# A change to a kernel

A Trainium2 kernel in Tile for eight cores. Each change is traced through the code before it is run; then its result is given, and at the end why.

## The inputs

From the reference program:

~~~python
D_MODEL = 1024
BATCH = 1
SEQ = 1024
DEPTH = 1
HEAD_DIM = 64
QBLK = 128
RMS_EPS = 1e-6
NEG = -1e30
FORCE = 1e30
A_HEADS = 4
A_QK = HEAD_DIM // 2
A_V = HEAD_DIM
B_HEADS = 4
B_KV = 2
B_WINDOW = 128
C_HEADS = 8
C_KV = 2
CMP_LEN = 32
CMP_STRIDE = 16
CMP_HID = 128
SLC_LEN = 64
SLC_TOPN = 8
SLC_QBLK = 64
C_WINDOW = 512
A_W = A_HEADS * A_V
B_W = B_HEADS * HEAD_DIM
C_W = C_HEADS * HEAD_DIM
D_MIX = A_W + B_W + C_W
KV_B = B_KV * HEAD_DIM
KV_C = C_KV * HEAD_DIM
N_GATES = 3 * C_HEADS
SPLIT_SIZES = (A_W, A_W, A_W, A_W, B_W, KV_B, KV_B, B_W, C_W, KV_C, KV_C, KV_C, KV_C, KV_C, KV_C, N_GATES, C_W)
IN_COLS = 4 * A_W + 2 * B_W + 2 * KV_B + 2 * C_W + 6 * KV_C + N_GATES
kernel_name = 'hybrid_diffattn_swa_nsa_parallel_heads'
_drawn_inputs = setup_float32
def setup_float32(seed: int = 0) -> dict:
    key = jax.random.key(0)
    ks = jax.random.split(key, 17)
    f32 = jnp.float32
    nrm = lambda k, shape, sc: jax.random.normal(k, shape, dtype=f32) * sc
    return {
        'x': nrm(ks[0], (BATCH, SEQ, D_MODEL), 1.0),
        'norm_w': 1.0 + nrm(ks[1], (DEPTH, D_MODEL), 0.02),
        'w_in': nrm(ks[2], (DEPTH, D_MODEL, IN_COLS), D_MODEL ** -0.5),
        'w_out': nrm(ks[3], (DEPTH, D_MIX, D_MODEL), D_MIX ** -0.5),
        'diff_lq1': nrm(ks[4], (DEPTH, A_QK), 0.1),
        'diff_lk1': nrm(ks[5], (DEPTH, A_QK), 0.1),
        'diff_lq2': nrm(ks[6], (DEPTH, A_QK), 0.1),
        'diff_lk2': nrm(ks[7], (DEPTH, A_QK), 0.1),
        'diff_subln': 1.0 + nrm(ks[8], (DEPTH, A_V), 0.02),
        'sinks': nrm(ks[9], (DEPTH, B_HEADS), 1.0),
        'cmp_pe_k': nrm(ks[10], (DEPTH, CMP_LEN, HEAD_DIM), 0.1),
        'cmp_pe_v': nrm(ks[11], (DEPTH, CMP_LEN, HEAD_DIM), 0.1),
        'cmp_wk1': nrm(ks[12], (DEPTH, CMP_LEN * HEAD_DIM, CMP_HID), (CMP_LEN * HEAD_DIM) ** -0.5),
        'cmp_wk2': nrm(ks[13], (DEPTH, CMP_HID, HEAD_DIM), CMP_HID ** -0.5),
        'cmp_wv1': nrm(ks[14], (DEPTH, CMP_LEN * HEAD_DIM, CMP_HID), (CMP_LEN * HEAD_DIM) ** -0.5),
        'cmp_wv2': nrm(ks[15], (DEPTH, CMP_HID, HEAD_DIM), CMP_HID ** -0.5),
        'final_norm': 1.0 + nrm(ks[16], (D_MODEL,), 0.02),
    }
def setup_float32(seed=0):
    import zlib
    import numpy as np
    out = dict(_drawn_inputs(seed))
    spreads = {}
    factors = {'norm_w': 4.959,
     'diff_lq1': 4.69,
     'diff_lk1': 5.856,
     'diff_lq2': 8.0,
     'diff_lk2': 8.0,
     'diff_subln': 8.0,
     'sinks': 8.0,
     'cmp_pe_k': 8.0,
     'cmp_pe_v': 4.816,
     'cmp_wk1': 3.094,
     'cmp_wk2': 3.08,
     'final_norm': 2.86}
    for name, (base, spread) in spreads.items():
        noise = np.random.default_rng([zlib.crc32(name.encode()), seed]).standard_normal(out[name].shape)
        drawn = base * np.exp(spread * noise) if base else spread * noise
        out[name] = jnp.asarray(drawn.astype(out[name].dtype))
    for name, factor in factors.items():
        out[name] = (out[name] * factor).astype(out[name].dtype)
    return out
def setup_inputs():
    return {k: jnp.asarray(v).astype(jnp.bfloat16) for k, v in setup_float32(0).items()}
~~~

## The kernel

This version passes the check below. Parts that the changes do not touch are left out, as marked.

~~~python
import numpy as np
from concourse import mybir
import concourse.bass as bass
AF = mybir.ActivationFunctionType
ALU = mybir.AluOpType
AX = mybir.AxisListType
bf16 = mybir.dt.bfloat16
f16 = mybir.dt.float16
f32 = mybir.dt.float32
ALL = [list(range(8))]
BIG = 60000.0
def input_shard_spec():
# ... lines 13 to 15 left out
def _const_masks():
# ... lines 17 to 19 left out
    tri1 = BIG * (f > p)
    tri2 = BIG * (p > f)
    edge1 = BIG * (f <= p)
    edge2 = BIG * (p <= f)
    stair = BIG * ((f - 56) > np.floor((p - 31) / 16.0))
    return np.concatenate([ident, -BIG * ident, tri1, edge1, tri2, edge2, stair], 1).astype(np.float16)
def _const_cmaskT():
    n = np.arange(128)[:, None]
    t = np.arange(1024)[None, :]
    return (BIG * ((16 * n + 31 > t) & (n < 64))).astype(np.float16)
def _const_k():
    t = np.arange(1024)
    out = np.zeros((8, 4, 33, 1024), np.float32)
    for c in range(8):
# ... lines 34 to 36 left out
        out[c, 2, t // 64, t] = -BIG
        tb = np.arange(640) + 512 * (c % 2) - 128
        out[c, 3, 16, :640] = np.where(tb >= 0, _slope(4, c // 2) * tb, -BIG)
# ... lines 40 to 66 left out
VB, GL = 128, 193
F3 = 196
def kernel(tc, ins, outs):
# ... lines 70 to 78 left out
    tm4 = nc.tensor.snap((tpid % 2) * 4)
# ... lines 80 to 84 left out
    with tc.sbuf_pool(name="sb", bufs=1) as sp, tc.sbuf_pool(name="pp", bufs=20) as ppool, \
# ... lines 86 to 93 left out
        dma(out=xk[:], in_=x[0, bass.ds(pid * 128, 128), :])
# ... lines 95 to 102 left out
            dma(out=t[:, :, 0:hi - lo], in_=wv_[:, :, lo:hi])
            return t
        kall = sp.tile([128, 4, 1024], f16, name="kall")
        qall = sp.tile([128, 4, 1024], f16, name="qall")
# ... lines 107 to 112 stand in the diff
        ckv = ck_d[bass.ds(pid, 1)].rearrange("o r i t -> (o r) i t")
        wqc0 = wload(1792, 2048)
        dma(out=kall[64:97, :, :], in_=ckv)
        wqc1 = wload(2048, 2304)
# ... lines 117 to 131 left out
        dma(out=kC[64:97, :], in_=ckc_d[bass.ds(pid, 1), :, :].rearrange("o r t -> (o r) t"))
        held["d"].append(dma(out=wc1[:, 1], in_=ins["cmp_wv1"][0].rearrange("(l p) h -> p l h", p=128)))
        xo = sp.tile([128, 1024], bf16, name="xo")
        cfs = sp.tile([128, 68], f32, name="cfs")
        cforce, sinkp = cfs[:, 0:64], cfs[:, 64:68]
        dma(out=cfs[:], in_=cfs_d[bass.ds(pid, 1), :, :].rearrange("o p b -> (o p) b"))
        sinkb = sp.tile([128, 1], bf16, name="sinkb")
        dma(out=sinkb[:], in_=ins["sinks"][0:1, bass.ds(half, 1)].partition_broadcast(128))
# ... lines 140 to 142 left out
        def xload(b):
            dma(out=xo[16 * b:16 * b + 16, :], in_=x[0, bass.ds(pid * 16 + 128 * b, 16), :])
# ... lines 145 to 149 left out
        lq = sp.tile([128, 4, 32], bf16, name="lq")
# ... lines 151 to 153 left out
        for k in range(0, 8, 4):
            for i, (lo, n, off) in enumerate(((0, 256, 768), (256, 256, 1536), (512, 512, 3096))):
                gload(k, lo, n, off)
                if k == 0 and i < 2:
                    for m in range(2):
                        dma(out=lq[:, 2 * i + m, :], in_=ins[lqn[2 * i + m]][0, :].partition_broadcast(128))
# ... lines 160 to 172 left out
        with tc.manual_schedule(engines={ET.PE, ET.DVE, ET.Activation, ET.Pool}):
            eps = sp.tile([128, 1], f32, name="eps")
            nc.vector.memset(eps[:], 1e-6)
            warm = sp.tile([128, 1], f32, name="warm")
            nc.scalar.activation(warm[:], eps[:], AF.Sqrt)
            mhalf = sp.tile([128, 4], f32, name="mhalf")
            nc.gpsimd.memset(mhalf[:], -0.5)
            snd1 = sp.tile([128, 8, F1], f16, name="snd1")
            nc.gpsimd.memset(snd1[64:128, :, 0:128], 0.0)
            nc.gpsimd.memset(snd1[:, :, VA + 64:F1], 1.0)
            snd2 = sp.tile([128, 8, F2], f16, name="snd2")
            nc.gpsimd.memset(snd2[64:128, :, 256:384], 0.0)
            nc.gpsimd.memset(snd2[:, :, VS:F2].rearrange("p s (a d) -> p s a d", d=65)[:, :, :, 64:65], 1.0)
            snd3 = sp.tile([128, 8, F3], f16, name="snd3")
            nc.gpsimd.memset(snd3[:, :, VB + 64:VB + 65], 1.0)
            land1 = sp.tile([128, 8, F1], f16, name="land1")
# ... lines 189 to 195 stand in the diff
            nc.gpsimd.memset(kC[0:64, :], 0.0)
            oab = sp.tile([128, 8, 128], f16, name="oab")
            nc.gpsimd.memset(oab[:, :, 64:128], 0.0)
            VC = sp.tile([128, 65], f16, name="VC")
            nc.gpsimd.memset(VC[:], 0.0)
            nc.gpsimd.memset(VC[0:64, 64:65], 1.0)
            identb = sp.tile([32, 32], bf16, name="identb")
            nc.vector.tensor_copy(identb[:], ident[0:32, 0:32])
# ... lines 204 to 209 left out
            def norm_steps(xin, i, dst):
                st = {}
                def a():
                    junk = sp.tile([128, 1024], bf16, name="junk")
                    nc.scalar.activation(junk[:], xin, AF.Square, scale=1.0 / 32, accum_out=ss[:, i:i + 1])
                def b():
                    if i == 0:
                        nc.scalar.activation(rs[:, i:i + 1], ss[:, i:i + 1], AF.Sqrt, bias=eps[:, 0:1])
                        nc.vector.reciprocal(rs[:, i:i + 1], rs[:, i:i + 1])
                        nc.scalar.activation(warm[:], ss[:, i:i + 1], AF.Exp)
                    else:
                        nc.gpsimd.tensor_scalar(out=rs[:, i:i + 1], in0=ss[:, i:i + 1], scalar1=1e-6, scalar2=None, op0=ALU.add)
                        nc.gpsimd.tensor_tensor(out=rs[:, i:i + 1], in0=rs[:, i:i + 1], in1=mhalf[:, 0:1], op=ALU.pow)
                def c():
                    st["xn"] = sp.tile([128, 1024], f16, name="xn")
                    nc.vector.tensor_scalar(out=st["xn"][:], in0=xin, scalar1=rs[:, i:i + 1], scalar2=None, op0=ALU.mult)
                def d(g):
                    T = p1.tile([128, 4, 128], f16, name="s1")
                    for k in range(4):
                        nc.tensor.transpose(T[:, k, :], st["xn"][:, (4 * g + k) * 128:(4 * g + k + 1) * 128], ident)
                    if g == 0:
                        nc.vector.tensor_tensor(out=dst[:, 0:4, :], in0=T[:],
                                                in1=nwf[:, 0:4].unsqueeze(2).broadcast_to([128, 4, 128]), op=ALU.mult)
                    else:
                        for k in range(4):
                            nc.scalar.mul(dst[:, 4 + k, :], T[:, k, :], nwf[:, 4 + k:5 + k])
                return [a, b, c, lambda: d(0), lambda: d(1)]
            xkT = sp.tile([128, 8, 128], f16, name="xkT")
            for f in norm_steps(xk[:], 0, xkT):
# ... lines 239 to 243 left out
                for k in range(8):
                    nc.tensor.matmul(ps, lhsT=xkT[:, k, :], rhs=wt[:, k, lo:hi], start=(k == 0), stop=(k == 7))
            def share(snd, dst, stream):
                with tc.collective(replica_groups=ALL, shared_outs=[dst], sems=1, stream=stream) as cc:
# ... lines 248 to 255 stand in the diff
                    return len(self.kb[j]) == self.wb + 1 and self.kb[j][0] == k
                def p1(self):
                    self.nm2 = sm.tile([128, 2, 4], f32, name="nm2")
                    self.two = []
                    pieces = []
                    for j in range(self.n):
                        ks = self.kb[j]
                        if len(ks) > 4:
                            self.two.append(j)
                            pieces.append((j, 1, ks[:len(ks) - 4]))
                            ks = ks[len(ks) - 4:]
                        pieces.append((j, 0, ks))
# ... lines 268 to 276 left out
                    def step(es):
                        S = p1.tile([128, 512], f32, name="s1")
                        o = 0
                        runs = []
# ... lines 281 to 288 stand in the diff
                                nc.tensor.matmul(S[:, o + (w_ - 1) * 128:o + w_ * 128], lhsT=negI, rhs=tri1, start=False, stop=True,
                                                 skip_group_check=True)
                            r = runs[-1] if runs else None
                            if r and r[2] == part and r[3] == w_ and r[1] + r[4] == j:
                                r[4] += 1
                            else:
                                runs.append([o, j, part, w_, 1])
                            o += w_ * 128
                        for o, j, part, w_, m in runs:
                            nc.vector.tensor_reduce(out=self.nm2[:, part, j:j + m],
                                                    in_=S[:, o:o + m * w_ * 128].rearrange("p (a c) -> p a c", a=m),
                                                    axis=AX.X, op=ALU.max, negate=True)
                    return [lambda es=es: step(es) for es in banks]
                def m1(self):
                    nm = self.nm2[:, 0, 0:self.n]
                    if self.two:
                        a, b = self.two[0], self.two[-1] + 1
                        nc.vector.tensor_tensor(out=self.nm2[:, 0, a:b], in0=self.nm2[:, 0, a:b], in1=self.nm2[:, 1, a:b], op=ALU.min)
# ... lines 307 to 313 stand in the diff
                    blocks = {}
                    for j in range(self.n):
                        for k in self.kb[j]:
# ... lines 317 to 326 left out
                    def step(es):
                        S = p2.tile([128, 512], f32, name="s2")
                        p = ppool.tile([128, 512], bf16, name="P")
                        o = 0
# ... lines 331 to 337 stand in the diff
                                    nc.tensor.matmul(S[:, o + i * 128:o + i * 128 + 128], lhsT=negI, rhs=tri2, start=False, stop=True,
                                                     skip_group_check=True)
                                if self.edge(j, k):
                                    nc.tensor.matmul(S[:, o + i * 128:o + i * 128 + 128], lhsT=negI, rhs=edge2, start=False, stop=True,
# ... lines 342 to 344 left out
                        nc.scalar.activation(p[:, 0:o], S[:, 0:o], AF.Exp)
                    return [lambda es=es: step(es) for es in banks]
                def pv(self):
                    def step(j):
                        if j == 0:
                            self.acc = pacc.tile([128, 4, 65], f32, name="acc")
                        for k in self.kb[j]:
                            nc.tensor.matmul(self.acc[:, j, :], lhsT=self.P[j, k], rhs=self.V(k),
                                             start=(k == self.kb[j][0]), stop=(k == self.kb[j][-1]))
                    return [lambda j=j: step(j) for j in range(self.n)] + [lambda: self.out(self)]
            def mrow(nm16, q, qbs):
                R = p2.tile([128, 512], f32, name="s2")
                n = len(qbs)
                for j in range(n):
                    nc.tensor.matmul(R[96:97, j * 128:(j + 1) * 128], lhsT=nm16[:, j:j + 1], rhs=ident, start=True, stop=True)
                nc.scalar.copy(q[96:97, qbs[0] * 128:(qbs[0] + n) * 128], R[96:97, 0:n * 128])
            def spread(lst, lo, hi):
                n = len(lst)
                return [(lo + (hi - lo) * (i + 0.5) / n, f) for i, f in enumerate(lst)]
            def run(*groups):
                for _, f in sorted([e for g in groups for e in g], key=lambda e: e[0]):
                    f()
            def stage(cur=None, nxt=None, prev=None, *extra):
                groups = list(extra)
                if cur:
                    groups.append(spread(cur.p2(), 0.0, 0.97))
                if nxt:
                    groups.append(spread(nxt.p1(), 0.0, 0.72))
                    groups.append([(0.74, nxt.m1), (0.86, nxt.m2)])
                if prev:
                    groups.append(spread(prev.pv(), 0.1, 1.0))
                run(*groups)
            gates = land3[:, 1:9, GL:GL + 3]
            oc = sp.tile([128, 8, 64], f32, name="oc")
            och = sp.tile([128, 8, 64], f16, name="och")
            def out_A(u):
                g = slice(u.qbs[0], u.qbs[0] + 4)
                rl = sm.tile([128, 4], f32, name="rl")
                nc.vector.reciprocal(rl[:], u.acc[:, :, 64])
                nc.vector.tensor_tensor(out=oab[:, g, 0:64], in0=u.acc[:, :, 0:64],
                                        in1=rl[:].unsqueeze(2).broadcast_to([128, 4, 64]), op=ALU.mult)
            nsink = sp.tile([128, 4], f32, name="nsink")
# ... lines 387 to 397 stand in the diff
                nc.vector.tensor_tensor(out=oab[:, bass.ds(vm4, 4), 64:128], in0=u.acc[:, :, 0:64],
                                        in1=rl[:].unsqueeze(2).broadcast_to([128, 4, 64]), op=ALU.mult)
            def c_out(acc, qbs, gi, mode, guard=False):
                n = len(qbs)
# ... lines 402 to 408 left out
                nc.vector.tensor_tensor(out=r, in0=r, in1=gates[:, qbs[0]:qbs[0] + n, gi], op=ALU.mult)
                if n == 4:
                    c = slice(qbs[0], qbs[0] + 4)
                    tmp = oc[:, c, :] if mode == "first" else sm.tile([128, 4, 64], f32, name="ct")[:]
                    nc.vector.tensor_tensor(out=tmp, in0=acc[:, :, 0:64], in1=r.unsqueeze(2).broadcast_to([128, 4, 64]), op=ALU.mult)
                    if mode != "first":
                        nc.gpsimd.tensor_tensor(out=(och if mode == "last" else oc)[:, c, :], in0=oc[:, c, :], in1=tmp, op=ALU.add)
                    return
                for j, b in enumerate(qbs):
                    nc.vector.scalar_tensor_tensor(out=(och if mode == "last" else oc)[:, b, :], in0=acc[:, j, 0:64],
                                                   scalar=rl[:, j:j + 1], in1=oc[:, b, :], op0=ALU.mult, op1=ALU.add)
            def vland(t, off):
                return lambda k: t[:, k, off:off + 65]
            def keys(qbs, wb):
                return [list(range(max(0, b - wb), b + 1)) for b in qbs]
            def unit_A(qbs):
                return Unit(kA, qA, qbs, keys(qbs, 8), 8, vland(land1, VA), out_A)
            def unit_W(qbs, mode):
                return Unit(kW, qW, qbs, keys(qbs, 4), 4, vland(land2, VW), lambda u: c_out(u.acc, qbs, 2, mode))
# ... lines 428 to 434 stand in the diff
                def a():
                    mrow(mc[g], qW, qbs)
# ... lines 437 to 443 stand in the diff
                def d():
                    st["acc"] = pacc.tile([128, 4, 65], f32, name="acc")
                    for j in range(4):
                        nc.tensor.matmul(st["acc"][:, j, :], lhsT=st["p"][:, j * 128:(j + 1) * 128], rhs=VC[:], start=True, stop=True)
                def e():
                    c_out(st["acc"], qbs, 0, mode, guard=True)
                return [a, b, d, e]
            XK = sp.tile([128, 1056], f16, name="XK")
            XV = sp.tile([128, 1056], f16, name="XV")
# ... lines 453 to 456 left out
            def compress_steps(i, t):
                def a():
                    nc.vector.tensor_copy(t[0:64, 16:1040].rearrange("p (r t) -> p r t", r=8), land2[64 * i:64 * i + 64, :, 0:128])
                    nc.vector.tensor_copy(t[64:128, 16:1039], t[0:64, 17:1040])
                def b():
                    peT = p2.tile([128, 16], bf16, name="s2")
                    nc.tensor.transpose(peT[:], pe[:, i, :], identb[0:16, 0:16])
                    nc.scalar.copy(t[:, 0:16:2], peT[:, 0:8])
                    nc.scalar.copy(t[:, 1040:1056:2], peT[:, 8:16])
                def c():
                    ps = p2.tile([128, 65], f32, name="s2")
                    for l in range(16):
                        o = slice(0, 64) if l < 8 else slice(1, 65)
                        base = 2 * l if l < 8 else 16 + 2 * l
                        nc.tensor.matmul(ps[:, o], lhsT=wc1[:, i, l, :], rhs=t[:, base:base + 1009:16],
                                         start=(l == 0), stop=True, skip_group_check=True)
                    nc.vector.tensor_copy(hb[:, i:i + 1], ps[:, 0:1])
                    nc.vector.tensor_tensor(out=hb[:, i:i + 1], in0=hb[:, i:i + 1], in1=ps[:, 64:65], op=ALU.add)
                    nc.vector.tensor_scalar(out=z[:, i, 0:63], in0=ps[:, 1:64], scalar1=hb[:, i:i + 1], scalar2=None, op0=ALU.add)
                    nc.scalar.activation(u_[:, i, 0:63], z[:, i, 0:63], AF.Tanh, scale=0.5)
                def d():
                    nc.vector.scalar_tensor_tensor(out=h1[:, i, 0:63], in0=u_[:, i, 0:63], scalar=1.0, in1=z[:, i, 0:63],
                                                   op0=ALU.add, op1=ALU.mult)
                def e():
                    if i == 0:
                        kcp = p2.tile([64, 63], f32, name="s2")
                        nc.tensor.matmul(kcp[:], lhsT=wc2[:, 0:64], rhs=h1[:, 0, 0:63], start=True, stop=True)
                        nc.vector.tensor_scalar(out=kC[0:64, 0:63], in0=kcp[:], scalar1=0.5, scalar2=None, op0=ALU.mult)
                    else:
                        vcp = p2.tile([64, 64], f32, name="s2")
                        nc.tensor.matmul(vcp[0:63, :], lhsT=h1[:, 1, 0:63], rhs=wc2[:, 64:128], start=True, stop=True)
                        nc.vector.tensor_scalar(out=VC[0:63, 0:64], in0=vcp[0:63, :], scalar1=0.5, scalar2=None, op0=ALU.mult)
# ... lines 489 to 497 left out
            def imp_steps():
                st = {}
                def scores(g):
                    SC = p1.tile([128, 4, 64], f32, name="s1")
                    for j in range(4):
                        b = 4 * g + j
                        nc.tensor.matmul(SC[:, j, :], lhsT=qW[0:96, b * 128:(b + 1) * 128], rhs=kC[0:96, 0:64], start=True, stop=False)
                        nc.tensor.matmul(SC[:, j, :], lhsT=negI, rhs=stair[:, 56 - 8 * b:120 - 8 * b], start=False, stop=True)
                    nc.vector.tensor_reduce(out=nmc[:, 4 * g:4 * g + 4], in_=SC[:], axis=AX.X, op=ALU.max, negate=True)
                    if g:
                        nc.vector.tensor_tensor(out=E[:], in0=SC[:], in1=nmc[:, 4:8].unsqueeze(2).broadcast_to([128, 4, 64]), op=ALU.add)
                        nc.scalar.activation(E[:], E[:], AF.Exp)
                    nc.vector.tensor_scalar(out=mc[g][:], in0=nmc[:, 4 * g:4 * g + 4], scalar1=1.0 / 64, scalar2=BIG, op0=ALU.mult, op1=ALU.min)
                def c():
                    nc.vector.tensor_reduce(out=lc[:], in_=E[:], axis=AX.X, op=ALU.add)
                    nc.vector.reciprocal(lc[:], lc[:])
                    nc.vector.tensor_tensor(out=E[:], in0=E[:], in1=lc[:].unsqueeze(2).broadcast_to([128, 4, 64]), op=ALU.mult)
                    Ev = E[:].rearrange("p b n -> p (b n)")
                    nc.vector.scalar_tensor_tensor(out=Ef[:].rearrange("p a i -> p (a i)"), in0=Ev, scalar=1.17549435e-38, in1=Ev,
                                                   op0=ALU.is_ge, op1=ALU.mult)
                def d():
                    impf = imp[:].rearrange("p b j -> p (b j)")
                    nc.vector.tensor_scalar(out=t3[:].rearrange("p b j -> p (b j)"), in0=Ef[:, :, 3], scalar1=0.5, scalar2=None, op0=ALU.mult)
                    nc.vector.tensor_tensor(out=impf, in0=Ef[:, :, 0], in1=Ef[:, :, 1], op=ALU.add)
                    nc.vector.tensor_tensor(out=impf, in0=impf, in1=Ef[:, :, 2], op=ALU.add)
                    nc.vector.tensor_tensor(out=imp[:], in0=imp[:], in1=t3[:], op=ALU.add)
                    release("o", nc.vector.tensor_tensor(out=imp[:, :, 1:16], in0=imp[:, :, 1:16], in1=t3[:, :, 0:15], op=ALU.add))
                    with tc.collective(replica_groups=ALL, shared_outs=[impr[:]], sems=1, stream="d") as cc:
                        (recv,) = cc.sems
# ... lines 527 to 532 stand in the diff
                a0 = impr[:, bass.ds(vg4, 1), :].rearrange("p o f -> p (o f)")
                a1 = impr[:, bass.ds(vg4 + 1, 1), :].rearrange("p o f -> p (o f)")
                a2 = impr[:, bass.ds(vg4 + 2, 1), :].rearrange("p o f -> p (o f)")
                a3 = impr[:, bass.ds(vg4 + 3, 1), :].rearrange("p o f -> p (o f)")
                nc.vector.tensor_tensor(out=scf, in0=a0, in1=a1, op=ALU.add)
                nc.vector.tensor_tensor(out=scf, in0=scf, in1=a2, op=ALU.add)
                nc.vector.tensor_tensor(out=scf, in0=scf, in1=a3, op=ALU.add)
                nc.vector.tensor_tensor(out=scf, in0=scf, in1=cforce, op=ALU.add)
                m8 = sp.tile([128, 4, 8], f32, name="m8")
                rp = sp.tile([128, 4, 16], f32, name="rp")
                for j in range(4):
                    nc.vector.max(m8[:, j, :], sc[:, j, :])
# ... lines 545 to 550 stand in the diff
                nc.vector.tensor_copy(qS[64:80, 512:1024], U[64:80, :])
            def ab_exchange():
                with tc.collective(replica_groups=ALL, shared_outs=[rab[:]], sems=1, stream="e") as cc:
                    (recv,) = cc.sems
                    cc.remote_dma_broadcast_einops(rab[:], oab[:], remote_sem=recv, rearrange="R (S p) b f -> S (b p) R f")
                    cc.wait_inc(recv, 16, acquire=[rab[:]])
            rab = sp.tile([128, 8, 128], f16, name="rab")
            def kcopies():
                nc.vector.tensor_copy(qW[0:64, :].rearrange("p (r t) -> p r t", r=8), land2[0:64, :, 256:384])
# ... lines 560 to 562 left out
            def bcopies():
                nc.vector.tensor_copy(kB[0:64, 0:640].rearrange("p (r t) -> p r t", r=5), land3[64:128, bass.ds(vm4, 5), 0:128])
                nc.vector.tensor_copy(qB[0:64, 0:512].rearrange("p (r t) -> p r t", r=4), land3[0:64, bass.ds(vm4 + 1, 4), 0:128])
# ... lines 566 to 568 left out
            A0, A1 = unit_A([0, 1, 2, 3]), unit_A([4, 5, 6, 7])
            W0, W1 = unit_W([0, 1, 2, 3], "first"), unit_W([4, 5, 6, 7], "mid")
            S0 = unit_S([0, 1, 2, 3], "last")
            S1a, S1b = unit_S([4, 5], "last"), unit_S([6, 7], "last")
# ... lines 573 to 578 left out
            for s in range(4):
                nc.vector.tensor_scalar(out=snd1[0:32, s::4, 0:128], in0=psq[32 * s:32 * s + 32, :, :], scalar1=32.0 ** -0.5,
                                        scalar2=None, op0=ALU.mult)
# ... lines 582 to 587 left out
            for b in range(2):
# ... lines 589 to 591 left out
                for a in range(2):
                    o, i_ = snd2[0:64, 4 * b + a:4 * b + 4:2, 256:384], ps[64 * a:64 * a + 64]
                    if b:
                        nc.vector.tensor_scalar(out=o, in0=i_, scalar1=0.125, scalar2=None, op0=ALU.mult)
# ... lines 596 to 608 left out
            for f in A0.p1():
# ... lines 610 to 628 left out
            for hh in range(2):
                for r in range(2):
                    nc.vector.tensor_scalar(out=s3[0:64, :, hh, r, 0:128], in0=ps[64 * hh:64 * hh + 64, 0:2, :], scalar1=0.125,
                                            scalar2=None, op0=ALU.mult)
# ... lines 633 to 638 left out
            for g in range(2):
                nc.vector.tensor_copy(snd3[:, 4 * g:4 * g + 4, VB:VB + 64],
                                      ps[:, 64 * g:64 * g + 64].unsqueeze(1).broadcast_to([128, 4, 64]))
            eg = sp.tile([128, 24], f32, name="eg")
            nc.scalar.activation(eg[:], ps[:, 128:152], AF.Exp, scale=-1.0)
            nc.vector.tensor_scalar(out=eg[:], in0=eg[:], scalar1=1.0, scalar2=None, op0=ALU.add)
            nc.vector.reciprocal(eg[:], eg[:])
            release("d", nc.vector.tensor_copy(snd3[:, :, GL:GL + 3], eg[:].rearrange("p (s i) -> p s i", s=8)))
            share(snd3[:], land3[:, 1:9, :], "c")
            xoT = sp.tile([128, 8, 128], f16, name="xoT")
            G = sp.tile([128, 1024], f16, name="G")
            gu = sp.tile([128, 1024], f32, name="gu")
            nlam = sp.tile([128, 1], f32, name="nlam")
            y = sp.tile([128, 1024], f16, name="y")
            yT = sp.tile([128, 8, 128], f16, name="yT")
# ... lines 654 to 668 stand in the diff
                    GP = pj.tile([128, 512], f32, name="pj")
                    def mm(ks):
                        for k in ks:
                            nc.tensor.matmul(GP[:], lhsT=xoT[:, k, :], rhs=gw[:, k, c], start=(k == 0), stop=(k == 7))
                    def act():
                        nc.scalar.activation(gu[:, c], GP[:], AF.Tanh, scale=0.5)
                        nc.vector.scalar_tensor_tensor(out=gu[:, c], in0=gu[:, c], scalar=1.0, in1=GP[:], op0=ALU.add, op1=ALU.mult)
                    return [lambda i=i: mm(range(2 * i, 2 * i + 2)) for i in range(4)] + [act]
                def fin():
                    nc.gpsimd.tensor_scalar(out=G[:, 256:1024], in0=gu[:, 256:1024], scalar1=0.5, scalar2=None, op0=ALU.mult)
                    sub4 = sp.tile([128, 64], f32, name="sub4")
                    nc.gpsimd.tensor_scalar(out=sub4[:], in0=sub[:], scalar1=0.4, scalar2=None, op0=ALU.mult)
                    nc.gpsimd.tensor_tensor(out=G[:, 0:256].rearrange("p (h d) -> p h d", h=4), in0=gu[:, 0:256].rearrange("p (h d) -> p h d", h=4),
                                            in1=sub4[:].unsqueeze(1).broadcast_to([128, 4, 64]), op=ALU.mult)
                return half(0) + half(1) + [fin]
            def a_combine():
                nc.vector.scalar_tensor_tensor(out=oa[:], in0=ra[:, :, 1, 0:64], scalar=nlam[:, 0:1], in1=ra[:, :, 0, 0:64],
                                               op0=ALU.mult, op1=ALU.add)
                sq = sp.tile([128, 4, 64], f32, name="sq")
                nc.gpsimd.tensor_tensor(out=sq[:], in0=oa[:], in1=oa[:], op=ALU.mult)
                sa = sp.tile([128, 4], f32, name="sa")
                nc.vector.tensor_reduce(out=sa[:], in_=sq[:], axis=AX.X, op=ALU.add)
                nc.gpsimd.tensor_scalar(out=sa[:], in0=sa[:], scalar1=1.0 / 64, scalar2=1e-6, op0=ALU.mult, op1=ALU.add)
                nc.gpsimd.tensor_tensor(out=sa[:], in0=sa[:], in1=mhalf[:], op=ALU.pow)
                nc.gpsimd.tensor_tensor(out=oa[:], in0=oa[:], in1=sa[:].unsqueeze(2).broadcast_to([128, 4, 64]), op=ALU.mult)
                nc.gpsimd.tensor_tensor(out=y[:, 0:256].rearrange("p (h d) -> p h d", h=4), in0=oa[:],
                                        in1=G[:, 0:256].rearrange("p (h d) -> p h d", h=4), op=ALU.mult)
                for h in range(2):
                    pr = slice(64 * h, 64 * h + 64)
                    nc.gpsimd.tensor_tensor(out=y[pr, 256:512].rearrange("p (h d) -> p h d", h=4), in0=ra[pr, :, h, 64:128],
                                            in1=G[pr, 256:512].rearrange("p (h d) -> p h d", h=4), op=ALU.mult)
            def a_project():
                T = p1.tile([128, 8, 128], f16, name="s1")
                for k in range(4):
                    nc.tensor.transpose(T[:, k, :], y[:, k * 128:(k + 1) * 128], ident)
                nc.vector.tensor_copy(yT[:, 0:4, :], T[:, 0:4, :])
                identB = sp.tile([128, 128], bf16, name="identB")
                nc.gpsimd.tensor_copy(identB[:], ident)
                for n in range(2):
                    c = slice(n * 512, (n + 1) * 512)
                    o = pj.tile([128, 512], f32, name="pj")
                    nc.tensor.matmul(o[:], lhsT=identB[:], rhs=xo[:, c], start=True, stop=True)
                    for k in range(4):
                        nc.tensor.matmul(o[:], lhsT=yT[:, k, :], rhs=wo[:, k, c], start=False, stop=True, skip_group_check=True)
                    O.append(o)
# ... lines 714 to 720 left out
            def c_exchange(lo, n):
                pr = slice(16 * lo, 16 * (lo + n))
                with tc.collective(replica_groups=ALL, shared_outs=[rc[pr]], sems=1, stream=f"c{lo}") as cc:
                    (recv,) = cc.sems
                    cc.remote_dma_broadcast_einops(rc[pr], och[:, lo:lo + n, :], remote_sem=recv, rearrange="R (S p) b f -> S (b p) R f")
                    cc.wait_inc(recv, 16, acquire=[rc[pr]])
            def finish_steps(lo, n):
                m = 16 * n
                pr = slice(16 * lo, 16 * lo + m)
                def a():
                    nc.vector.tensor_tensor(out=y[pr, 512:1024], in0=rc[pr].rearrange("p r f -> p (r f)"), in1=G[pr, 512:1024], op=ALU.mult)
                    T = p1.tile([128, 8, 128], f16, name="s1")
                    for k in range(4):
                        nc.tensor.transpose(T[:, k, 0:m], y[pr, 512 + k * 128:512 + (k + 1) * 128], ident[pr, pr])
                    nc.vector.tensor_copy(yT[:, 4:8, pr], T[:, 0:4, 0:m])
                def b(i):
                    c = slice(i * 512, (i + 1) * 512)
                    for k in range(4, 8):
                        nc.tensor.matmul(O[i][pr, :], lhsT=yT[:, k, pr], rhs=wo[:, k, c], start=False, stop=True, skip_group_check=True)
                    nc.scalar.activation(fj[pr, c], O[i][pr, :], AF.Square, scale=1.0 / 32, accum_out=fs[pr, i:i + 1])
                    nc.vector.tensor_tensor(out=fo[pr, c], in0=O[i][pr, :], in1=fn[pr, c], op=ALU.mult)
                def d():
                    nc.vector.scalar_tensor_tensor(out=fs[pr, 2:3], in0=fs[pr, 0:1], scalar=1e-6, in1=fs[pr, 1:2], op0=ALU.add, op1=ALU.add)
                    nc.gpsimd.tensor_tensor(out=fs[pr, 3:4], in0=fs[pr, 2:3], in1=mhalf[pr, 0:1], op=ALU.pow)
                def e():
                    nc.vector.tensor_scalar(out=yo[pr, 0:512], in0=fo[pr, 0:512], scalar1=fs[pr, 3:4], scalar2=None, op0=ALU.mult)
# ... lines 747 to 751 left out
                    with tc.collective(replica_groups=ALL, shared_outs=[ev[pr]], sems=1, stream=f"e{lo}") as cc:
                        (recv,) = cc.sems
                        cc.remote_dma_broadcast_einops(ev[pr], yo[pr], remote_sem=recv, repeat="R p f -> S p R f")
# ... lines 755 to 758 left out
            def pipe(cur, mid, nxt, prev, *extra):
                groups = [[(lo + (hi - lo) * (i + 0.5) / len(st), f) for i, f in enumerate(st)] for st, lo, hi in extra]
                if cur:
                    groups.append(spread(cur.p2(), 0.0, 1.0))
                if mid:
                    groups.append([(0.0, mid.m1), (0.3, mid.m2)])
                if nxt:
                    groups.append(spread(nxt.p1(), 0.0, 1.0))
                if prev:
                    groups.append(spread(prev.pv(), 0.1, 1.0))
                run(*groups)
# ... lines 770 to 793 stand in the diff
~~~

## The check

Each version is built for the chip and then run in the instruction-level simulator with its race detector on. The run must end, and the outputs must be finite and agree with the reference within bounds. A version can fail by a data race, a semaphore race, a deadlock, NaN or inf, wrong values, a read of memory that it has not written, or a refusal by the build. The simulator fills memory that was never written with NaN and refuses most reads of bytes that still belong to an earlier tile. Tile gives a tile its slot at its first write; tiles of one tag take their slots in the order in which the code first writes them, while other ready work may be reordered; a deadlock over slots is found when the kernel is built. The race detector takes semaphore waits and drains, with what follows from them, as order. Queue order serves between TensorE's matmuls and transposes, except in the row-tile case below; on another engine it does not order a compute instruction's write after an earlier compute instruction's read, whatever the distance. It also counts as data races, when nothing orders them, two engines on one PSUM bank and 32-partition quadrant, reads included; two matmuls from different row tiles of one tiling mode into one bank and quadrant; and two Pool instructions in which different Q7 cores both read or both write the same 16 partitions, the cores being counted from each operand's start partition. A wait on an engine's compute instruction covers its earlier compute instructions. Most reads of SBUF or PSUM bytes last written under another tensor's name are refused, padding included.

## Change 1, to the kernel above

~~~diff
--- before.py
+++ after.py
@@ -107,6 +107,8 @@
         kA, kW, kS, kB = (kall[:, i, :] for i in range(4))
         qA, qW, qS, qB = (qall[:, i, :] for i in range(4))
         kC = sp.tile([128, 128], f16, name="kC")
+        nc.gpsimd.memset(kall[96:128, :, :], 0.0)
+        nc.gpsimd.memset(kC[96:128, :], 0.0)
         wqa = wload(0, 256)
         wka = wload(256, 512)
         wva = wload(512, 768)
@@ -189,7 +191,7 @@
             land2 = sp.tile([128, 8, F2], f16, name="land2")
             land3 = sp.tile([128, 9, F3], f16, name="land3")
             nc.gpsimd.memset(land3[:, 0, :], 0.0)
-            nc.vector.memset(qall[64:96, :, :], 1.0)
+            nc.vector.memset(qall[64:128, :, :], 1.0)
             nc.vector.memset(qS[64:80, 0:512], 0.0)
             nc.gpsimd.memset(kA[32:64, :], 0.0)
             nc.gpsimd.memset(qA[32:64, :], 0.0)
@@ -248,8 +250,8 @@
                     cc.remote_dma_broadcast_einops(dst, snd, remote_sem=cc.sems[0], rearrange="R p S f -> S p R f")
                     cc.wait_inc(cc.sems[0], 16, acquire=[dst])
             class Unit:
-                def __init__(self, kt, qt, qbs, kb, wb, V, out, fix=None):
-                    self.kt, self.qt, self.qbs, self.kb, self.wb, self.V, self.out, self.fix = kt, qt, qbs, kb, wb, V, out, fix
+                def __init__(self, kt, qt, qbs, kb, wb, V, out, fix=None, post=None):
+                    self.kt, self.qt, self.qbs, self.kb, self.wb, self.V, self.out, self.fix, self.post = kt, qt, qbs, kb, wb, V, out, fix, post
                     self.n = len(qbs)
                     self.P = {}
                 def edge(self, j, k):
@@ -281,8 +283,8 @@
                         for j, part, ks in es:
                             w_ = len(ks)
                             q = self.qbs[j]
-                            nc.tensor.matmul(S[:, o:o + w_ * 128], lhsT=self.qt[0:96, q * 128:(q + 1) * 128],
-                                             rhs=self.kt[0:96, ks[0] * 128:(ks[-1] + 1) * 128], start=True, stop=True)
+                            nc.tensor.matmul(S[:, o:o + w_ * 128], lhsT=self.qt[:, q * 128:(q + 1) * 128],
+                                             rhs=self.kt[:, ks[0] * 128:(ks[-1] + 1) * 128], start=True, stop=True)
                             if self.edge(j, ks[0]):
                                 nc.tensor.matmul(S[:, o:o + 128], lhsT=negI, rhs=edge1, start=False, stop=True, skip_group_check=True)
                             if ks[-1] == self.kb[j][-1]:
@@ -307,7 +309,9 @@
                     self.m16 = sm.tile([128, 4], f16, name="m16")
                     if self.fix:
                         self.fix(self, nm)
-                    nc.vector.tensor_scalar(out=self.m16[:, 0:self.n], in0=nm, scalar1=1.0 / 64, scalar2=BIG, op0=ALU.mult, op1=ALU.min)
+                    nc.vector.tensor_scalar(out=self.m16[:, 0:self.n], in0=nm, scalar1=64.0, scalar2=1.0 / 64, op0=ALU.add, op1=ALU.mult)
+                    if self.post:
+                        self.post(self)
                 def m2(self):
                     mrow(self.m16, self.qt, self.qbs)
                 def p2(self):
@@ -331,7 +335,7 @@
                         for k, js in es:
                             n = len(js) * 128
                             q0 = self.qbs[js[0]] * 128
-                            nc.tensor.matmul(S[:, o:o + n], lhsT=self.kt[0:97, k * 128:(k + 1) * 128], rhs=self.qt[0:97, q0:q0 + n],
+                            nc.tensor.matmul(S[:, o:o + n], lhsT=self.kt[:, k * 128:(k + 1) * 128], rhs=self.qt[:, q0:q0 + n],
                                              start=True, stop=True)
                             for i, j in enumerate(js):
                                 if self.kb[j][-1] == k:
@@ -387,11 +391,12 @@
             es = sp.tile([128, 4], f32, name="es")
             def fix_B(u, nm):
                 nc.vector.tensor_scalar(out=sinkp, in0=sinkp, scalar1=sinkb[:, 0:1], scalar2=None, op0=ALU.add)
-                nc.vector.tensor_scalar(out=nsink[:], in0=sinkp, scalar1=-1.0, scalar2=None, op0=ALU.mult)
+                nc.vector.tensor_scalar(out=nsink[:], in0=sinkp, scalar1=-1.0, scalar2=-64.0, op0=ALU.mult, op1=ALU.add)
                 nc.vector.tensor_tensor(out=nm, in0=nm, in1=nsink[:], op=ALU.min)
-            def out_B(u):
+            def post_B(u):
                 nc.vector.scalar_tensor_tensor(out=es[:], in0=u.m16[:], scalar=64.0, in1=sinkp, op0=ALU.mult, op1=ALU.add)
                 nc.scalar.activation(es[:], es[:], AF.Exp)
+            def out_B(u):
                 rl = sm.tile([128, 4], f32, name="rl")
                 nc.vector.tensor_tensor(out=rl[:], in0=u.acc[:, :, 64], in1=es[:], op=ALU.add)
                 nc.vector.reciprocal(rl[:], rl[:])
@@ -428,7 +433,7 @@
             def unit_S(qbs, mode):
                 return Unit(kS, qS, qbs, keys(qbs, 8), 8, vland(land2, VS), lambda u: c_out(u.acc, qbs, 1, mode))
             Bu = Unit(kB, qB, [0, 1, 2, 3], [[j, j + 1] for j in range(4)], 1,
-                      lambda k: land3[:, bass.ds(tm4 + k, 1), VB:VB + 65].rearrange("p o f -> p (o f)"), out_B, fix_B)
+                      lambda k: land3[:, bass.ds(tm4 + k, 1), VB:VB + 65].rearrange("p o f -> p (o f)"), out_B, fix_B, post_B)
             def cmp_steps(g, mode):
                 qbs = [4 * g + j for j in range(4)]
                 st = {}
@@ -437,7 +442,7 @@
                 def b():
                     S = p2.tile([128, 512], f32, name="s2")
                     c = slice(g * 512, (g + 1) * 512)
-                    nc.tensor.matmul(S[:], lhsT=kC[0:97, :], rhs=qW[0:97, c], start=True, stop=False)
+                    nc.tensor.matmul(S[:], lhsT=kC[:], rhs=qW[:, c], start=True, stop=False)
                     nc.tensor.matmul(S[:], lhsT=negI, rhs=cmt[:, c], start=False, stop=True)
                     st["p"] = ppool.tile([128, 512], bf16, name="P")
                     nc.scalar.activation(st["p"][:], S[:], AF.Exp)
@@ -527,6 +532,7 @@
                         cc.remote_dma_broadcast_einops(impr[:], imp[:].rearrange("p b j -> p (b j)"), remote_sem=recv, repeat="R p f -> S p R f")
                         cc.wait_inc(recv, 16, acquire=[impr[:]])
                 return [lambda: scores(1), c, d, lambda: scores(0)]
+            sst = {}
             def selection():
                 sc = sp.tile([128, 4, 16], f32, name="sc")
                 scf = sc[:].rearrange("p b j -> p (b j)")
@@ -545,6 +551,9 @@
                     nc.vector.match_replace(rp[:, j, :], m8[:, j, :], sc[:, j, :], 3e38)
                 un = sp.tile([128, 4, 16], f16, name="un")
                 nc.vector.tensor_scalar(out=un[:], in0=rp[:], scalar1=2e38, scalar2=BIG, op0=ALU.is_lt, op1=ALU.mult)
+                sst["un"] = un
+            def selection_b():
+                un = sst["un"]
                 U = p2.tile([128, 512], f16, name="s2")
                 for j in range(4):
                     nc.tensor.transpose(U[64:80, j * 128:(j + 1) * 128], un[:, j, :], ident)
@@ -654,15 +663,20 @@
             oa = sp.tile([128, 4, 64], f32, name="oa")
             ra = rab[:].rearrange("p (h m) f -> p h m f", m=2)
             O = []
-            def lam():
-                lp = sp.tile([128, 2, 32], f32, name="lp")
-                nc.gpsimd.tensor_tensor(out=lp[:, 0, :], in0=lq[:, 0, :], in1=lq[:, 1, :], op=ALU.mult)
-                nc.gpsimd.tensor_tensor(out=lp[:, 1, :], in0=lq[:, 2, :], in1=lq[:, 3, :], op=ALU.mult)
-                ls = sp.tile([128, 2], f32, name="ls")
-                nc.vector.tensor_reduce(out=ls[:], in_=lp[:], axis=AX.X, op=ALU.add)
-                nc.scalar.activation(ls[:], ls[:], AF.Exp)
-                nc.vector.tensor_tensor(out=nlam[:], in0=ls[:, 1:2], in1=ls[:, 0:1], op=ALU.subtract)
-                nc.vector.tensor_scalar(out=nlam[:], in0=nlam[:], scalar1=-0.2, scalar2=None, op0=ALU.add)
+            lp = sp.tile([128, 2, 32], f32, name="lp")
+            ls = sp.tile([128, 2], f32, name="ls")
+            def lam_steps():
+                def a():
+                    nc.gpsimd.tensor_tensor(out=lp[:, 0, :], in0=lq[:, 0, :], in1=lq[:, 1, :], op=ALU.mult)
+                    nc.gpsimd.tensor_tensor(out=lp[:, 1, :], in0=lq[:, 2, :], in1=lq[:, 3, :], op=ALU.mult)
+                def b():
+                    nc.vector.tensor_reduce(out=ls[:], in_=lp[:], axis=AX.X, op=ALU.add)
+                def c():
+                    nc.scalar.activation(ls[:], ls[:], AF.Exp)
+                def d():
+                    nc.vector.tensor_tensor(out=nlam[:], in0=ls[:, 1:2], in1=ls[:, 0:1], op=ALU.subtract)
+                    nc.vector.tensor_scalar(out=nlam[:], in0=nlam[:], scalar1=-0.2, scalar2=None, op0=ALU.add)
+                return [a, b, c, d]
             def gate_steps():
                 def half(n):
                     c = slice(n * 512, (n + 1) * 512)
@@ -770,24 +784,24 @@
             A0.m1()
             pipe(None, None, A1, None, ([A0.m2], 0.2, 0.3), ([kcopies], 0.5, 0.5))
             pipe(A0, A1, W0, None, ([bcopies], 0.9, 0.9))
-            pipe(A1, W0, Bu, A0, (compress_steps(0, XK), 0.0, 0.8), (norm_steps(xo[:], 1, xoT), 0.0, 0.9))
-            pipe(W0, Bu, S0, A1, (imp_steps(), 0.0, 0.7), (compress_steps(1, XV), 0.2, 1.0))
+            kc_, vc_ = compress_steps(0, XK), compress_steps(1, XV)
+            pipe(A1, W0, Bu, A0, (kc_, 0.0, 0.8), (norm_steps(xo[:], 1, xoT), 0.0, 0.9), (vc_[:2], 0.6, 0.9))
+            im = imp_steps()
+            pipe(W0, Bu, S0, A1, (im[:3], 0.0, 0.4), (im[3:], 0.7, 0.8), (vc_[2:4], 0.1, 0.5), (vc_[4:], 0.6, 0.6), (lam_steps(), 0.2, 1.0))
             gs = gate_steps()
             c0s, c1s = cmp_steps(0, "mid"), cmp_steps(1, "first")
-            pipe(Bu, S0, W1, None, (c1s[:2], 0.1, 0.4), (c0s[:2], 0.3, 0.6), (W0.pv(), 0.1, 0.6),
-                 (c1s[2:], 0.65, 0.7), (c0s[2:], 0.9, 1.0), (gs[:5], 0.3, 1.0))
-            run([(0, selection)])
-            pipe(S0, W1, S1a, Bu, (gs[5:], 0.2, 1.0), ([lam], 0.5, 0.5))
+            pipe(Bu, S0, W1, W0, (c0s[:2], 0.1, 0.4), ([selection, selection_b], 0.2, 1.1), (gs[:5], 0.2, 0.9))
+            run(spread(c1s[:1], 0, 0))
+            pipe(S0, None, S1a, None, ([c1s[1]], 0.1, 0.1), ([W1.m1], 0.0, 0.0), ([W1.m2], 0.35, 0.35), (c1s[2:], 0.2, 0.3), (c0s[2:], 0.4, 0.5),
+                 (gs[5:], 0.2, 1.0), (Bu.pv(), 0.6, 1.0))
             ab_exchange()
             pipe(W1, S1a, S1b, S0)
             c_exchange(0, 4)
-            pipe(S1a, S1b, None, W1, ([a_combine], 0.5, 0.5))
+            pipe(S1a, S1b, None, None, (W1.pv(), 0.0, 0.3), ([a_combine], 0.4, 0.4))
             fs0 = finish_steps(0, 4)
-            pipe(S1b, None, None, None, (S1a.pv(), 0.0, 0.3), ([lambda: c_exchange(4, 2)], 0.35, 0.35),
-                 ([a_project], 0.4, 0.4), (fs0, 0.6, 1.0))
+            pipe(S1b, None, None, None, (S1a.pv(), 0.0, 0.3), ([lambda: c_exchange(4, 2)], 0.35, 0.35))
             run(spread(S1b.pv(), 0, 1))
             c_exchange(6, 2)
-            for f in finish_steps(4, 2):
+            a_project()
+            for f in fs0 + finish_steps(4, 2) + finish_steps(6, 2):
                 f()
-            for f in finish_steps(6, 2):
-                f()
~~~

### Trace

1. Inventory.
- Two new Pool memsets zero `kall[96:128]` and `kC[96:128]` ahead of the loads. The `qall` memset of 1.0 grows from rows 64:96 to 64:128.
- `Unit` gets `post`. p1 goes from K=96 to K=128, p2 and the compressed-key matmul from K=97 to K=128.
- `m16` becomes (nm+64)/64 without the `BIG` clamp. `nsink` gains −64. `es` moves from `out_B` to `post_B`.
- `selection` is split through `sst`. `lam` becomes four steps, with `lp` and `ls` hoisted.
- The tail reorders W0.pv, W1.m1/m2, compression V, cmp steps, Bu.pv, W1.pv, `a_project` and the finish steps. Tags involved: "s1", "s2", "acc", "pj", "P", and the sm tags.

2. Are all 128 rows of each operand written? On the key side, rows 0:64 come from copies (with `kA[32:64]` zeroed), rows 64:97 from `dma(out=kall[64:97, :, :], in_=ckv)`, and rows 97:128 from the new memset. The memset also covers row 96, but it is written first in the program, so the tracked write-after-write makes the DMA wait and the constants survive. `kC` is the same: the memset of 96:128, then the DMA into `kC[64:97, :]`, with rows 0:64 zeroed and partly filled. On the query side the memset reaches row 127. Rows 97:127 contribute 1.0·0, which is finite. For Bu the read columns are `kB` 0:640 and `qB` 0:512, exactly what `bcopies` writes. Both Pool memsets start at partition 96 and span 32 rows, and no other printed Pool write touches those bytes. No NaN enters.

3. What does row 96 now add in p1? The constant table's line for row 32 is left out. Two printed lines fix the value: `m16` is scaled by 1/64, and `es` rebuilds the shift with `scalar=64.0`. So that key row is 64, and a query row of 1.0 adds 64 to every p1 score. Then nm = −(max+64), and (nm+64)/64 = −max/64, the old value. With two parts, `min` over `nm2` keeps the same offset in both. The identity needs the query row still to be 1.0 when p1 reads it, which is the next question.

4. Does any `mrow` overwrite row 96 before p1 of the same columns?
- qA: A0.p1 precedes A0.m2, which writes columns 0:512. A1.p1 reads 512:1024, so it still sees ones.
- qS: S0.m2 writes 0:512. S1a.p1 and S1b.p1 read 512:768 and 768:1024. S1a.m2 sits in the pipe of S1b.p1, but on blocks 4 and 5 only.
- qB has one unit, one p1, one m2.
- qW has two writers per block. W0.p1, W0.m2 and W0.p2 end before c0s[0] runs `mrow(mc[0], qW, ...)` in the Bu pipe. W1.p1 runs in that same Bu pipe on blocks 4–7, while c0s[0] writes blocks 0–3. Only after that pipe does `run(spread(c1s[:1], 0, 0))` write row 96 of blocks 4–7.

So every p1 sees 1.0.

5. The second half of the qW hazard: c1s[0] writes mc[1], c1s[1] reads it at 0.1, W1.m2 overwrites it at 0.35, and W1.p2 reads it in the next pipe. The sort gives 0.0 (W1.m1), 0.1, 0.35. For blocks 0–3, c0s[0] and c0s[1] fall at 0.175 and 0.325 with no later writer. `scores` still reads `qW[0:96]` and `kC[0:96]`, so mc carries no +64. Ordered.

6. Does removing `min BIG` let f16 overflow? A masked score is −60000·60000 = −3.6e9, and /64 would be infinite in f16. That needs a wholly masked row. Every causal unit's `keys` list ends at block b, whose diagonal is open under tri1. A wholly masked part 1 gives a huge nm that `min` with part 0 discards. For Bu, j=0 has block 1 as its diagonal. For S1 the own selection block must be chosen; `cforce` is added before the top eight are taken, although its table is not printed. The compressed rows, which can be wholly masked, keep their clamp in `scores`. The suspicion ends there.

7. The sink: nsink = −sink−64 and nm = −(max+64), so the minimum plus 64 over 64 is −max(max, sink)/64. `fix` updates `sinkp` before `post` reads it. `es` = exp(64·m16 + sink) uses the rounded m16 as before, and `out_B` reads `es` later. `es` has one writer sequence and only Bu uses it. As a gain, m16 no longer has to live until `out_B`.

8. Operand legality: `tensor_scalar` takes two immediates on SBUF f32 and writes f16. K=128 matmuls use full row tiles, like the `negI` matmuls into the same bank, so no row-tile conflict arises. The output stays at 512 fp32, one bank.

9. Selection: `sst["un"]` is set at 0.2+0.9·0.25 = 0.425 and read at 0.875. `impr` was sent in im[2], one pipe earlier. `selection_b` writes `qS[64:80, 512:1024]` before S1a.p1 in the next pipe. S0 reads columns 0:512 only.

10. Compression V: vc_ a and b at 0.675 and 0.825, then c, d at 0.2 and 0.4, e at 0.6. `VC` is therefore written a full pipe before c1s d. im steps come at about 0.07, 0.2 and 0.33, with scores(0) at 0.75, after kc_ finished `kC`.

11. Could lambda deadlock? Its steps land at 0.3, 0.5, 0.7 and 0.9. The Pool step waits for `lq`; the held `wc1[:, 1]` load stands ahead of that DMA in the code, and whether others do is left out. The printed `release("o", ...)` is on DVE at 0.33, before the DVE part of lambda at 0.5, and does not depend on Pool's lambda products. So that release cannot wait on it. `nlam` is ready well before `a_combine`.

12. Slots of "acc": W0.pv completes in the Bu pipe. Then c1s d/e at 0.225/0.275, c0s d/e at 0.425/0.475, and Bu.pv in 0.6–1.0. S0.pv, W1.pv, S1a.pv and S1b.pv each finish before the next. One accumulator is live at a time. "P": S0 (10 blocks), Bu (8) and two cmp tiles are far below 20 bufs, lighter than A0 with A1. `nm2` of W1 is read at 0.0, before S1a's first write of that tag. No slot cycle.

13. Modes of `oc`: blocks 4–7 get "first" from c1s at 0.275, "mid" from W1.pv, "last" from S1a/S1b. Blocks 0–3 get W0 "first", c0s "mid", S0 "last". Each sequence is kept, and `och` is complete before its exchange.

14. The tail: all `gs` steps end before `a_project` takes "pj" for `O`. `a_combine` runs after `ab_exchange`, which follows Bu.pv. `a_project` still precedes fs0, so `O`, `yT[:, 0:4]` and the start=True matmuls are in place before the start=False ones. Later exchanges move ahead of e0's, identically on every core. The left-out tail lines cannot be checked.

15. Weighing: nothing found fails. The riskiest new access is W1.p1 reading row 96 of qW, which must still be 1.0; `run(spread(c1s[:1], 0, 0))` placed after that pipe closes it. Residual doubt lies in the unseen held loads and tail lines. The forecast is a pass.

Verdict before the run: it passes the check (chance of passing: 86 in 100).

### Result

The version passed the check.

## Why change 1 passed

A near version produced NaN or inf:

~~~text
concourse.bass_interp.WorkerFailure: Worker process crashed during simulation: 1 (exit code 1), 2 (exit code 1), 3 (exit code 1), 5 (exit code 1), 7 (exit code 1)
Worker 1 raised bass_rust.NonfiniteError: dt.float32@s2_586_set:[[512, 128], [1, 512]]_acted has 201 nonfinite elements, 0.30670166015625%
(The other workers' errors are in this exception's `raised`, and on stderr.)
~~~

From that version to this one:

~~~diff
--- before.py
+++ after.py
@@ -108,4 +108,6 @@
         qA, qW, qS, qB = (qall[:, i, :] for i in range(4))
         kC = sp.tile([128, 128], f16, name="kC")
+        nc.gpsimd.memset(kall[96:128, :, :], 0.0)
+        nc.gpsimd.memset(kC[96:128, :], 0.0)
         wqa = wload(0, 256)
         wka = wload(256, 512)
@@ -178,5 +180,4 @@
             mhalf = sp.tile([128, 4], f32, name="mhalf")
             nc.gpsimd.memset(mhalf[:], -0.5)
-            nc.gpsimd.memset(kall[96:128, :, :], 0.0)
             snd1 = sp.tile([128, 8, F1], f16, name="snd1")
             nc.gpsimd.memset(snd1[64:128, :, 0:128], 0.0)
@@ -196,5 +197,4 @@
             nc.gpsimd.memset(qA[32:64, :], 0.0)
             nc.gpsimd.memset(kC[0:64, :], 0.0)
-            nc.gpsimd.memset(kC[96:128, :], 0.0)
             oab = sp.tile([128, 8, 128], f16, name="oab")
             nc.gpsimd.memset(oab[:, :, 64:128], 0.0)
~~~

It could most easily have broken in row 96 of the keys. `nc.gpsimd.memset(kall[96:128, :, :], 0.0)` overlaps `dma(out=kall[64:97, :, :], in_=ckv)`, and `nc.gpsimd.memset(kC[96:128, :], 0.0)` overlaps the load into `kC[64:97, :]`. Tile keeps two writes of the same bytes in the order in which the code gives them. Both memsets now stand before the loads, so the loaded row 96 lies on top and rows 97 to 127 stay zero.

The near version had both memsets after the loads, so row 96 was wiped. That row carries the stabiliser: `mrow` puts m16 into query row 96, and the key side multiplies it, by 64 as `scalar=64.0` in `post_B` implies (the table line is left out). With zeros there the maximum is never subtracted, and `nc.scalar.activation(p[:, 0:o], S[:, 0:o], AF.Exp)` takes raw scores.

The message fits: an activation on a [128, 512] tile of tag "s2" gives 201 nonfinite elements of 65536, which is 0.3067%. So few elements suggests overflow of the largest scores. Which unit's tile it was is not named; likely a unit's p2, with the compressed-key exp also possible. The deciding rule, write order on overlapping bytes, comes from the code and Tile's dependency tracking.

On a chip. No chip run of this version is shown, and a pass in the simulator leaves that open.

The trace in hindsight. The forecast was right. Step 2 decided it: it named the overlap on row 96 and closed it by the program order of memset and DMA, which is exactly what the near version reversed. The plural in step 14 is loose: only `c_exchange(6, 2)` moves ahead of e0's exchange, since `c_exchange(4, 2)` at 0.35 already stood before `fs0`. Recounted: pipe positions in steps 5, 9, 10, 11 and 12, and 3.6e9/64, which exceeds f16's range.

Step 3's value 64 rests on a left-out table line; steps 6, 11 and 14 rest partly on the unprinted `cforce` table, held loads and finish lines. The pass settles these doubts for the simulator: no deadlock from the moved lambda steps, no infinite m16 without the clamp on these inputs, and no fault in the reordered tail.

To carry over. When a change zero-fills padding rows so that a matmul can use all 128, check whether the fill overlaps a loaded row, and that the fill stands before that load in the code.
